# Trunk layer: SSD and short-convolution mixer, cross-attention, gated FFN, normalisation

A Trainium2 kernel in Tile, and a series of changes to it. Each change is traced through the code, then its result is given.

The kernel streams weight chunks over the SP queue into `raw` tiles, splits each into a high and a low F32R part, and multiplies them on PE into PSUM accumulators from the pools `acc` and `msc`. PE and SP run in code order under `manual_schedule`, while ready work on the other engines may be reordered. Each `unit` multiplies its chunks and, after its first part, calls `step()`, which advances a list of generator processes that scale, transpose and post-process finished columns. Shared units of the input projection compute one chunk of two columns with seven products through four extra `msc` tiles that `in_post` combines; they make no step, and `settle` flushes delayed PSUM reads before them. Data dependencies on tiles are tracked, and a tile takes its slot at its first write, in code order within its tag.

## The inputs

The reference program's inputs, by name, type and shape:

~~~text
x: float32 [1, 256, 2048]
mem: float32 [1, 256, 2048]
norm_mix: float32 [1, 2048]
w_in: float32 [1, 2048, 11296]
ssd_conv_w: float32 [1, 4, 3072]
ssd_conv_b: float32 [1, 3072]
dt_bias: float32 [1, 32]
a_log: float32 [1, 32]
d_skip: float32 [1, 32]
ssd_norm: float32 [1, 2048]
sc_conv_w: float32 [1, 3, 2048]
sc_norm: float32 [1, 2048]
w_out: float32 [1, 4096, 2048]
mem_norm: float32 [2048]
norm_xa: float32 [1, 2048]
w_q: float32 [1, 2048, 512]
w_k: float32 [1, 2048, 512]
w_v: float32 [1, 2048, 512]
w_o: float32 [1, 512, 2048]
norm_ffn: float32 [1, 2048]
w_gate: float32 [1, 2048, 5632]
w_up: float32 [1, 2048, 5632]
w_down: float32 [1, 5632, 2048]
norm_final: float32 [2048]
~~~

## The kernel

This version passes the check below. Parts that the changes do not touch are left out, as marked.

~~~python
import concourse.bass as bass
import concourse.tile as tile
from concourse import mybir
F32 = mybir.dt.float32
F32R = mybir.dt.float32r
AF = mybir.ActivationFunctionType
ALU = mybir.AluOpType
PSUM = bass.MemoryType.PSUM
DRAM = bass.MemoryType.DRAM
T = 256
D = 2048
KT = D // 128
FF = 5632
FT = FF // 128
FN = FF // 512
SEVEN = {n: 3 if n < 10 else 2 for n in range(1, 11)}
IN_SEVEN = {2: 3, 4: 2, 8: 2, 10: 2, 12: 2, 14: 2, 16: 2, 18: 2, 20: 2}
OUT_GAPS = (2, 5, 4, 5)
GAPS = {0: (2, 4, 5, 4, 5, 4), 2: (2, 3, 2, 3, 2, 3, 2, 3)}
H = 32
EPS = 1e-5
NEG = -3.0e38
XSCALE = 128.0 ** -0.5
_W = [("nmix", 16), ("nmem", 16), ("nxa", 16), ("nffn", 16),
      ("nssd", 16), ("nsc", 16), ("cw", 96), ("cb", 24), ("sw", 48),
      ("dsk", 16), ("dtb", 32), ("alog", 32)]
VOFF, _o = {}, 0
for _n, _k in _W:
    VOFF[_n] = _o
    _o += _k
NV = _o
ZT, XT, BT, CT = 0, 16, 32, 36
SCOL = {"scu": 5152, "scb": 7200, "scc": 9248}
def mixer_groups():
    o = []
    for g in range(4):
        o += [("B", BT + g, g), ("C", CT + g, g)]
        z = [("z", ZT + t, t) for t in range(4 * g, 4 * g + 4)]
        x = [("xs", XT + t, t) for t in range(4 * g, 4 * g + 4)]
        o += z[0:2] + x[0:2] + z[2:4] + x[2:4]
    ssd = [o[i:i + 4] for i in range(0, 40, 4)]
    sc = [(k, n) for n in range(4) for k in ("scc", "scu", "scb")]
    return sc[0:2] + ssd[0:2] + [a for p in zip(sc[2:10], ssd[2:10]) for a in p] + sc[10:]
def out_order():
    late = (6, 7, 14, 15)
    return ([(n, c) for n in range(2) for c in range(KT) if c not in late] + [(n, c) for n in range(2) for c in late])
def in_units():
    o = []
    for n in range(2, 22, 2):
        g, u = [[("in", n + i, c) for c in range(KT // 2)] for i in range(2)]
        k = g[1:] + u[1:] if n in IN_SEVEN else g + u
        plain = [[(a,) for a in k[i:i + 2]] for i in range(0, len(k), 2)]
        k = IN_SEVEN.get(n, 0)
        o += plain[:k] + ([[(g[0], u[0])]] if k else []) + plain[k:]
    return o
def ffn_units():
    o = [[((m, 0, c),)] for h in range(2) for m in "gu" for c in range(4 * h, 4 * h + 4)]
    for n in range(1, FN):
        if n in SEVEN:
            plan = {2: ("g2 g3 g4 u2 u3 u4", "g5 g6 g7 u5 u6 u7"),
                    3: ("g3 g4 u3", "g5 u4 g6", "g7 u5 u6 u7")}[SEVEN[n]]
            for q, rest in enumerate(plan):
                o.append([(("g", n, q), ("u", n, q))])
                k = [(a[0], n, int(a[1])) for a in rest.split()]
                o += [[(a,) for a in k[i:i + 2]] for i in range(0, len(k), 2)]
        else:
            o += [[((m, n, c),), ((m, n, c + 1),)] for m in "gu" for c in range(0, KT // 2, 2)]
    return o
def down_units():
    o = []
    for n in (0, 2):
        q = len(GAPS[n])
        plain = [("d", n + i, c) for i in range(2) for c in range(q, FT // 2)]
        tail = 2 if n == 0 else 4
        for c, k in enumerate(GAPS[n]):
            o += [[(a,) for a in plain[i:min(i + 2, k)]] for i in range(0, k, 2)]
            del plain[:k]
            o.append([(("d", n, c), ("d", n + 1, c))])
        o += [[(a,) for a in plain[i:min(i + 2, len(plain) - tail)]] for i in range(0, len(plain) - tail, 2)]
        o.append([(a,) for a in plain[-tail:]])
    return o
def out_units():
    o, q = [], len(OUT_GAPS)
    plain = [("wo", n, c) for n in (2, 3) for c in range(q, KT)]
    for c, k in enumerate(OUT_GAPS):
        o += [[(a,) for a in plain[i:min(i + 2, k)]] for i in range(0, k, 2)]
        del plain[:k]
        o.append([(("wo", 2, c), ("wo", 3, c))])
    return o + [[(a,) for a in plain[i:i + 2]] for i in range(0, len(plain), 2)]
def order_of(units):
    return [k for u in units for part in u for k in part]
# ... lines 92 to 101 left out
def trunk(tc, wst, vecs, xp, xtp, mp, mtp, wdt_in, nfin, outp):
# ... lines 103 to 110 left out
    with ExitStack() as ctx:
        E = ctx.enter_context
        cp = E(tc.tile_pool(name="const", bufs=1))
        rawp = E(tc.tile_pool(name="raw", bufs=6))
        hip = E(tc.tile_pool(name="hi", bufs=4))
        lop = E(tc.tile_pool(name="lo", bufs=4))
        sp = E(tc.tile_pool(name="slots", bufs=63))
        tp = E(tc.tile_pool(name="tmp", bufs=8))
        gtp = E(tc.tile_pool(name="gate", bufs=4))
        bp = E(tc.tile_pool(name="blocks", bufs=2))
        fp = E(tc.tile_pool(name="feat", bufs=3))
        accp = E(tc.tile_pool(name="acc", bufs=4, space=PSUM))
        mscp = E(tc.tile_pool(name="msc", bufs=4, space=PSUM))
        drp = E(tc.tile_pool(name="scr", bufs=1, space=DRAM))
        E(tc.manual_schedule(engines={mybir.EngineType.PE, mybir.EngineType.SP}))
        cnt = [0]
        def nm(s):
            cnt[0] += 1
            return f"{s}{cnt[0]}"
        def slot(shape=(128, 512), dt=F32):
            return sp.tile(list(shape), dt, tag="s", name=nm("s"))
        def tmp(shape=(128, T)):
            return tp.tile(list(shape), F32, tag="t", name=nm("t"))
        def acc():
            return accp.tile([128, 512], F32, tag="a", name=nm("a"))
        def msc():
            return mscp.tile([128, 512], F32, tag="m", name=nm("m"))
# ... lines 138 to 146 left out
        def load_to(n):
            while nload[0] < min(n, len(plan)):
# ... lines 149 to 152 left out
                r = rawp.tile([128, 1024], F32, tag="r", name=nm("r"))
# ... lines 154 to 160 left out
        def pair_sums(key, u):
            g = held.pop(key)
            a, b = slice(0, 512), slice(512, 1024)
            f = bp.tile([128, 1024], F32, tag="b", name=nm("b"))
# ... lines 165 to 174 left out
        def split_to(n):
            while nsplit[0] < min(n, len(plan)):
# ... lines 177 to 183 left out
                h = hip.tile([128, 1024], F32R, tag="h", name=nm("h"))
                l = lop.tile([128, 1024], F32R, tag="l", name=nm("l"))
# ... lines 186 to 193 left out
        vec = cp.tile([128, NV], F32, name="vec")
        def v(name, i):
            return vec[:, VOFF[name] + i:VOFF[name] + i + 1]
        def hilo_scaled(src, gain):
            a = slot(dt=F32R)
            act(a[:, 0:T], src, AF.Identity, scale=gain)
            stt(a[:, T:], src, gain, a[:, 0:T].bitcast(F32), ALU.mult, ALU.subtract)
            return a
        def hilo(src):
            a = slot(dt=F32R)
            nc.scalar.copy(a[:, 0:T], src)
            tt(a[:, T:], src, a[:, 0:T].bitcast(F32), ALU.subtract)
            return a
# ... lines 207 to 213 left out
        def small(name):
            return cp.tile([128, 2], F32, tag=name, name=nm(name), bufs=4)
# ... lines 216 to 227 left out
        def inv_rms(e, n):
            r = small("rr")
            with tc.high_priority():
                ts(e, e, 1.0 / n, EPS, ALU.mult, ALU.add)
                gtt(r, e, half[:, 0:2], op=ALU.pow)
            return r
        def bcast(r):
            ps = msc()
            for tb in range(2):
                nc.tensor.transpose(ps[:, tb * 128:tb * 128 + 128],
                                    r[:, tb:tb + 1].to_broadcast([128, 128]), ident)
            return ps
        def tok_mm(ps, key, blocks, tbs, start, stop, ks=(0, 1)):
            h, l = fin(key)
            for i in ks:
                w = slice(i * 512, i * 512 + 512)
                for tb in tbs:
                    ah, al = blocks(i, tb)
                    first = start if isinstance(start, bool) else tb in start
                    mm(ps[tb], ah, h[:, w], start=first and i == ks[0], stop=False)
                    mm(ps[tb], al, h[:, w], start=False, stop=False)
            for i in ks:
                for tb in tbs:
                    mm(ps[tb], blocks(i, tb)[0], l[:, i * 512:i * 512 + 512], start=False, stop=stop and i == ks[-1])
        def side_blocks(tiles, k0):
            def blocks(i, tb):
                a = tiles[k0 + i]
                hi, lo = a if isinstance(a, tuple) else (a[:, 0:T], a[:, T:])
                return hi[:, tb * 128:tb * 128 + 128], lo[:, tb * 128:tb * 128 + 128]
            return blocks
        def turn_blocks(src):
            t = bp.tile([128, 1024], F32, tag="b", name=nm("b"))
            for tb in range(2):
                nc.vector.transpose(t[:, tb * 512:tb * 512 + 512], src[tb])
            return t
        def scaled(accs, r, adds=None):
            o = [slot() for _ in range(2)]
            for tb in range(2):
                src = accs[tb]
                if adds is not None:
                    c, op = adds[tb]
                    tt(o[tb], src, c, op)
                    src = o[tb]
                act(o[tb], src, AF.Identity, scale=r[:, tb:tb + 1])
            return o
        def put(t):
            w = drp.tile([2, 128, 512], F32, tag="w", name=nm("w"), bufs=2)
            nc.sync.dma_start(w.rearrange("t p k -> p t k"), t.rearrange("p (t k) -> p t k", t=2))
            return w
        def get(w):
            d = fp.tile([128, 1024], F32, tag="f", name=nm("f"))
            nc.sync.dma_start(d.rearrange("p (x c) -> p x c", x=8),
                              w.rearrange("t (a i) (b c) -> (i b) (t a) c", a=4, b=4))
            return d.rearrange("p (x f j) -> p f x j", x=8, f=4)
        now = [0]
        procs = []
        ready = {}
        def step():
            alive = []
            cur = list(procs)
            procs.clear()
            for p in cur:
                try:
                    next(p)
                    alive.append(p)
                except StopIteration:
                    pass
            procs[:0] = alive
        pending = []
        def later(f):
            pending.append(f)
            yield
            if f in pending:
                pending.remove(f)
                f()
        def settle():
            while pending:
                pending.pop(0)()
        def done(k):
            ready[k] = now[0]
        def is_ready(k):
            return ready.get(k, 1 << 30) < now[0]
        AHEAD = 6
        def unit(parts, post=None, steps=True):
            first = [index[k] for k in parts[0][0]]
            last = max([index[k] for ks, _ in parts for k in ks])
            load_to(last + AHEAD - 1)
            split_to(last + 1)
            for i, (ks, fn) in enumerate(parts):
                fn()
                if i == 0:
                    if steps:
                        step()
                    split_to(last + 3)
            load_to(last + AHEAD)
            if post is not None:
                procs.extend(post if isinstance(post, list) else [post])
            now[0] += 1
        def fin(key):
            i = index[key]
            return his[i], los.get(i)
        U = cp.tile([128, T], F32, name="U")
        ident = cp.tile([128, 128], F32, name="ident")
        half = cp.tile([128, 8], F32, name="half")
        c0 = VOFF["nmix"] + 16
        wdt = slot()
        mraw, xraw = {}, {}
        def load_pair(src, dst, i):
            t = slot()
            nc.sync.dma_start(t, src[i])
            dst[i] = t
        xraw[0] = slot()
        nc.sync.dma_start(xraw[0][:, 0:T], xp[0][:, 0:T])
# ... lines 341 to 344 left out
        def load_tok(i):
            t = slot()
            nc.sync.dma_start(t, xtp[i // 4][:, (i % 4) * 512:(i % 4) * 512 + 512])
            xtok[i] = t
        def ahead_of(i, f):
            before.setdefault(i, []).append(f)
# ... lines 351 to 368 left out
        scales = {}
        def prep_x(kt):
            xn[kt] = hilo_scaled(xraw[kt // 2][:, (kt % 2) * T:(kt % 2) * T + T], v("nmix", kt))
        def prep_mem(kt):
            mh[kt] = hilo_scaled(mraw[kt // 2][:, (kt % 2) * T:(kt % 2) * T + T], v("nmem", kt))
        def until(u):
            while now[0] < u:
                yield
        def scales_of(name, tok, load):
            s = cp.tile([128, 2, 4], F32, name=name + "s")
# ... lines 379 to 392 left out
            scales[name] = cp.tile([128, 2], F32, name=name + "r")
            nc.vector.tensor_copy(scales[name], r)
        mtok = {}
        def load_mtok(i):
            t = slot()
            nc.sync.dma_start(t, mtp[i // 4][:, (i % 4) * 512:(i % 4) * 512 + 512])
            mtok[i] = t
        def x_scales():
            yield from until(6)
            yield from scales_of("x", xtok, None)
        def mem_scales():
            yield from until(60)
            yield from scales_of("mem", mtok, load_mtok)
        dtn = cp.tile([128, 2, H], F32, name="dtn")
        nacs = cp.tile([128, 2, H], F32, name="nacs")
        scr = drp.tile([H, 384], F32, name="acsT")
        def dt_proc():
# ... lines 410 to 422 left out
            with tc.high_priority():
# ... lines 424 to 437 left out
                tt(s, s, e, ALU.mult)
                s2 = tmp((128, 2, H))
                tt(s2, s, s, ALU.mult)
                p = tmp((128, 2, H))
                ts(p, s2, 1.0 / 17, None, ALU.mult)
                for c in (15, 13, 11, 9, 7, 5, 3):
                    stt(p, p, 1.0 / c, s2, ALU.add, ALU.mult)
                stt(p, p, 1.0, s, ALU.add, ALU.mult)
                ts(d, d, 0.0, None, ALU.max)
                stt(dtn, p, 2.0, d, ALU.mult, ALU.add)
                adt = tmp((128, 2, H))
                stt(adt, dtn, -1.0, na.unsqueeze(1).to_broadcast([128, 2, H]), ALU.mult, ALU.mult)
            done("dt")
            yield
            yield
            yield
            ps = msc()
            mm(ps[:, 0:H], U[:, 0:128], adt[:, 0, :], start=True, stop=True)
            mm(ps[:, H:2 * H], U[:, 128:], adt[:, 0, :], start=True, stop=False)
            mm(ps[:, H:2 * H], U[:, 0:128], adt[:, 1, :], start=False, stop=True)
            pt = msc()
            mm(pt[0:H, 0:T], adt[:, 0, :], U, start=True, stop=False)
            mm(pt[0:H, 128:T], adt[:, 1, :], U[:, 0:128], start=False, stop=True)
            act(nacs, ps[:, 0:2 * H].rearrange("p (b c) -> p b c", b=2), AF.Identity, scale=-1.0)
            at = slot()
            nc.scalar.copy(at[0:H, 0:T], pt[0:H, 0:T])
            nc.scalar.copy(at[0:H, T:384], pt[0:H, 128:T])
            nc.scalar.dma_start(scr, at[0:H, 0:384])
            yield from decay(0)
        procs.append(x_scales())
        procs.append(dt_proc())
        procs.append(mem_scales())
        posts = {}
        groups = mixer_groups()
        def group_post(n, accs):
            t = turn_blocks(scaled(accs, scales["x"], in_corr.pop(n, None)))
            yield
            w = put(t)
            yield
            d = get(w)
            yield
            if isinstance(groups[n], tuple):
                yield from posts[groups[n][0]](groups[n][1], d)
                return
            for f, (kind, _, j) in enumerate(groups[n]):
                p = posts[kind](j, d[:, f])
                if next(p, 0) is None:
                    procs.append(p)
                if f < 3 and not (kind == "xs" and j % 2 == 0):
                    yield
        def after(k, p):
            for _ in range(k):
                yield
            yield from p
        in_corr = {}
        shared, seven_a = {}, {}
        corr = {}
        def token_sums(key, parts, wide=False):
            xy = fp.tile([128, 1024], F32, tag="f", name=nm("f"))
            w = 512 // len(parts)
            for i, (hi, lo) in enumerate(parts):
                tt(xy[:, i * w:i * w + w], hi.bitcast(F32), lo.bitcast(F32), ALU.add)
            a11, a21, a12, a22, *o = [xy[:, i * 128:i * 128 + 128] for i in range(8)]
            tt(o[0], a21, a22, ALU.subtract)
            tt(o[1], a11, o[0], ALU.subtract)
            tt(o[2], a21, a11, ALU.subtract)
            tt(o[3], a12, o[1], ALU.subtract)
            seven_a[key] = []
            if wide:
                h, l = slot(dt=F32R), slot(dt=F32R)
                nc.scalar.copy(h, xy[:, 512:])
                tt(l, xy[:, 512:], h.bitcast(F32), ALU.subtract)
                seven_a[key] = [(h[:, j * 128:j * 128 + 128], l[:, j * 128:j * 128 + 128]) for j in range(4)]
                return
            for i in range(2):
                h, l = [tp.tile([128, T], F32R, tag="t", name=nm("t")) for _ in range(2)]
                y = xy[:, 512 + i * T:512 + i * T + T]
                nc.scalar.copy(h, y)
                tt(l, y, h.bitcast(F32), ALU.subtract)
                seven_a[key] += [(h[:, j * 128:j * 128 + 128], l[:, j * 128:j * 128 + 128]) for j in range(2)]
        def seven_mm(part, raw, sa, g, u, p, start, stop):
            gh, gl = fin(part[0])
            uh, ul = fin(part[1])
            t1, t2, t4 = pair_parts.pop(part[0])
            a, b = slice(0, 512), slice(512, 1024)
            for group in (((p[0], raw(0, 0), (gh[:, a], gl[:, a])), (g[0], raw(1, 0), (gh[:, b], gl[:, b]))),
                          ((p[3], sa[2], (uh[:, a], ul[:, a])), (p[1], sa[0], t1)),
                          ((p[2], sa[1], t2), (g[1], raw(1, 1), t4), (u[0], sa[3], (uh[:, b], ul[:, b])))):
                for ps, (ah, al), (bh, bl) in group:
                    mm(ps, ah, bh, start=any(ps is q for q in start), stop=False)
                    mm(ps, al, bh, start=False, stop=False)
                for ps, (ah, al), (bh, bl) in group:
                    mm(ps, ah, bl, start=False, stop=any(ps is q for q in stop))
        def first_unit(kt):
            def part(key, o, ps):
                tok_mm(ps, key, side_blocks(xn, kt - o), (0, 1), kt == 0, kt == KT - 1, (o,))
            def loads():
                if kt + 2 < KT:
                    prep_x(kt + 2)
            if kt == 0:
                unit([([("a0",)], lambda: (part(("a0",), 0, first[0]), loads())),
                      ([("b0",)], lambda: part(("b0",), 0, first[1]))])
            else:
                key = ("ab", kt)
                unit([([key], lambda: (part(key, 0, first[0]), part(key, 1, first[1]), loads()))],
                     [group_post(0, first[0]), after(2, group_post(1, first[1]))] if kt == KT - 1 else None)
        first = [[f(), f()] for f in (acc, msc)]
        with tc.manual_schedule(engines={mybir.EngineType.Activation, mybir.EngineType.DVE}):
            prep_x(0)
            split_to(1)
            split_to(2)
            prep_x(1)
        for kt in range(KT):
            first_unit(kt)
            if kt == 10:
                c = 0
                token_sums(("in", c), [(xn[2 * c + k][:, 0:T], xn[2 * c + k][:, T:]) for k in range(2)], True)
        ys = {}
        decs = {}
        def decay(g):
            h0 = 8 * g
            full, part = [], []
            decs[g] = full, part
            for i in range(4):
                t = slot()
                nc.scalar.dma_start(t.rearrange("p (h l) -> p h l", h=2),
                                  scr[h0 + 2 * i:h0 + 2 * i + 2, 0:T].unsqueeze(0).to_broadcast([128, 2, T]))
                full.append(t)
                if i % 2 == 0:
                    t = slot()
                    k = h0 + 2 * i
                    nc.scalar.dma_start(t.rearrange("p (h l) -> p h l", h=4),
                                      scr[k:k + 4, T:384].unsqueeze(0).to_broadcast([128, 4, 128]))
                    part.append(t)
            for i in range(4):
                t = full[i].rearrange("p (h l) -> p h l", h=2)
                nc.gpsimd.affine_select(out=t[:, :, 0:128], in_=t[:, :, 0:128], pattern=[[0, 2], [1, 128]],
                                        compare_op=ALU.is_ge, fill=NEG, base=0, channel_multiplier=-1)
                if i % 2 == 0:
                    t = part[i // 2].rearrange("p (h l) -> p h l", h=4)
                    nc.gpsimd.affine_select(out=t, in_=t, pattern=[[0, 4], [1, 128]],
                                            compare_op=ALU.is_ge, fill=NEG, base=0, channel_multiplier=-1)
            yield
            yield
            for i in range(4):
                yield
                for h in range(2):
                    b = nacs[:, :, h0 + 2 * i + h]
                    t = full[i][:, h * T:h * T + T]
                    act(t, t, AF.Exp, bias=b[:, 0:1])
                    t = part[i // 2][:, (i % 2) * T + h * 128:(i % 2) * T + h * 128 + 128]
                    act(t, t, AF.Exp, bias=b[:, 1:2])
                done(("dec", g, i))
        cbs = {}
        bct = {}
        def runs(a):
            return a.rearrange("p (x j) -> p x j", x=8)
        def conv_post(src, ct, dst, key):
            u = tmp()
            nc.scalar.copy(runs(u), src)
# ... lines 598 to 604 left out
        def b_post(g, src):
            bct[g] = slot()
            conv_post(src, 16 + g, bct[g][:, 0:T], ("B", g))
            return
            yield
        def c_post(g, src):
# ... lines 611 to 613 left out
            yield
            cb = msc()
            bt, ct = bct[g][:, 0:T], bct[g][:, T:]
            mm(cb[:, 0:T], bt[:, 0:128], ct, start=True, stop=True)
# ... lines 618 to 621 left out
            for i in range(4):
                yield
                while not is_ready(("dec", g, i)):
                    yield
                t = full[i].rearrange("p (h l) -> p h l", h=2)
                tt(t, t, cs[:, 0:T].unsqueeze(1).to_broadcast([128, 2, T]), ALU.mult)
                t = part[i // 2][:, (i % 2) * T:(i % 2) * T + T].rearrange("p (h l) -> p h l", h=2)
                tt(t, t, cs[:, T:384].unsqueeze(1).to_broadcast([128, 2, 128]), ALU.mult)
                done(("S", g, i))
        yzs = {}
        def xs_post(g, j, src):
            t = 4 * g + j
            xs = slot()
            conv_post(src, t, xs[:, 0:T], ("xs", t))
            yield
            yield
            yield
            pt = msc()
            for tb in range(2):
                nc.tensor.transpose(pt[:, tb * 128:tb * 128 + 128], xs[:, tb * 128:tb * 128 + 128], ident)
            xd = xs[:, T:].rearrange("p (b h f) -> p b h f", b=2, h=2)
            yield from later(lambda: tt(
                xd, pt[:, 0:T].rearrange("p (b h f) -> p b h f", b=2, h=2),
                dtn[:, :, 2 * t:2 * t + 2].unsqueeze(3).to_broadcast([128, 2, 2, 64]), ALU.mult))
            done(("xd", t))
            yield
            while not is_ready(("S", g, j | 1)):
                yield
            yield
            full, part = decs[g]
            yp = msc()
            f = full[j]
            q = part[j // 2]
            qo = (j % 2) * 256
            for i in range(2):
                mm(yp[64 * i:64 * i + 64, 0:T], xd[:, 0, i, :], f[:, i * T:i * T + T], start=True, stop=False)
            for i in range(2):
                mm(yp[64 * i:64 * i + 64, 128:T], xd[:, 1, i, :], q[:, qo + i * 128:qo + i * 128 + 128],
                   start=False, stop=True)
            yz = xs[:, 0:T]
            yield from later(lambda: stt(yz, xs[:, 0:T], v("dsk", t), yp[:, 0:T], ALU.mult, ALU.add))
            while not is_ready(("z", t)):
                yield
            tt(yz, yz, szs[t], ALU.mult)
            yzs[t] = yz
            if g not in sst:
                sst[g] = slot()[:, 0:T]
                act(sst[g], yz, AF.Square)
            else:
                sq = tmp()
                act(sq, yz, AF.Square)
                tt(sst[g], sst[g], sq, ALU.add)
            done(("yz", t))
            if j == 3:
                yield
                yield from norm_group([(yzs[4 * g + i], v("nssd", 4 * g + i), 4 * g + i) for i in range(4)],
                                      lambda a: feature_sums([a]), sst[g], 512, ("ssd", g))
        def norm_group(items, sums, sq, n, key):
            r = inv_rms(sums(sq), n)
            yield
            yield
            rb = bcast(r)
            normed = []
            def scale():
                for src, gain, dst in items:
                    y = tmp()
                    stt(y, src, gain, rb[:, 0:T], ALU.mult, ALU.mult)
                    normed.append((y, dst))
            yield from later(scale)
            for y, dst in normed:
                a = hilo(y)
                ys[dst] = a[:, 0:T], a[:, T:]
                if dst % 2:
                    yield
            done(key)
        sst = {}
        szs = {}
        def z_post(t, src):
            sz = slot()[:, 0:T]
            act(runs(sz), src, AF.Silu)
            szs[t] = sz
            done(("z", t))
            return
            yield
        scc, scv = {}, {}
        def pair(a):
            return a, a.rearrange("p (f x j) -> p f x j", f=2, x=8)
        def scc_post(n, src):
            scc[n] = src
            return
            yield
        def scu_post(n, src):
            c = scc.pop(n)
            scv[n] = [slot() for _ in range(2)]
            for i in range(2):
                u, ur = pair(gtp.tile([128, 512], F32, tag="g", name=nm("u")))
                tt(ur, src[:, 2 * i:2 * i + 2], c[:, 2 * i:2 * i + 2], ALU.mult)
                yield
                for f in range(2):
# ... lines 721 to 723 left out
                    for k in (1, 0):
                        d = 2 - k
                        stt(a[:, d:], b[:, 0:T - d], v("sw", 3 * j + k), a[:, d:], ALU.mult, ALU.add)
                yield
        def scb_post(n, src):
            sq = []
            for i in range(2):
                a, ar = pair(scv[n][i])
                tt(ar, ar, src[:, 2 * i:2 * i + 2], ALU.mult)
                q = gtp.tile([128, 512], F32, tag="g", name=nm("q"))
                act(q, a, AF.Square)
                sq.append(q)
            yield
            tt(sq[0], sq[0], sq[1], ALU.add)
            s = tmp()
            tt(s, sq[0][:, 0:T], sq[0][:, T:], ALU.add)
            t = tmp()
            nc.vector.transpose(t, s)
            e = cp.tile([128, 8], F32, tag="ge", name=nm("ge"), bufs=2)
            nc.vector.tensor_reduce(e, runs(t), axis=mybir.AxisListType.X, op=ALU.add)
            ts(e, e, 1.0 / 128, EPS, ALU.mult, ALU.add)
            r = cp.tile([128, 8], F32, tag="gr", name=nm("gr"), bufs=2)
            gtt(r, e, half, op=ALU.pow)
            yield
            rb = tmp()
            nc.vector.transpose(runs(rb), r.unsqueeze(2).to_broadcast([128, 8, 32]))
            for i in range(2):
                y = gtp.tile([128, 512], F32, tag="g", name=nm("y"))
                for f in range(2):
                    c = slice(f * T, f * T + T)
                    stt(y[:, c], scv[n][i][:, c], v("nsc", 4 * n + 2 * i + f), rb, ALU.mult, ALU.mult)
                hi, lo = slot(dt=F32R), slot(dt=F32R)
                nc.scalar.copy(hi, y)
                tt(lo, y, hi.bitcast(F32), ALU.subtract)
                for f in range(2):
                    c = slice(f * T, f * T + T)
                    ys[16 + 4 * n + 2 * i + f] = hi[:, c], lo[:, c]
                yield
        posts.update({"B": b_post, "C": c_post, "z": z_post, "scc": scc_post, "scu": scu_post, "scb": scb_post,
                      "xs": lambda t, src: xs_post(t // 4, t % 4, src)})
        def in_post(n, p):
            c11, c21, c12, c22 = [slot() for _ in range(4)]
            nc.scalar.copy(c11, p[0])
            tt(c22, p[2], c11, ALU.subtract)
            tt(c12, p[1], c22, ALU.add)
            tt(c21, p[3], c22, ALU.add)
            tt(c22, p[1], c21, ALU.add)
            in_corr[n] = (c11, ALU.add), (c21, ALU.subtract)
            in_corr[n + 1] = (c12, ALU.add), (c22, ALU.add)
        iaccs, begun_i = {}, set()
        def in_mm(part):
            _, n, c = part[0]
            if len(part) == 2:
                g, u, p = iaccs[n], iaccs[n + 1], shared["in", n]
                begins = [(g[0], (n, 0)), (g[1], (n, 1)), (u[0], (n + 1, 0))]
                seven_mm(part, side_blocks(xn, 2 * c), seven_a["in", c], g, u, p,
                         p + [q for q, k in begins if k not in begun_i], p)
                begun_i.update(k for _, k in begins)
                return
            start = tuple(tb for tb in range(2) if (n, tb) not in begun_i)
            begun_i.update([(n, 0), (n, 1)])
            tok_mm(iaccs[n], part[0], side_blocks(xn, 2 * c), (0, 1), start, c == KT // 2 - 1)
        for parts in in_units():
            keys = [k for part in parts for k in part]
            for _, n, c in keys:
                if n not in iaccs:
                    iaccs[n] = [acc(), acc()]
                if c == 1:
                    for one in [] if isinstance(groups[n], tuple) else groups[n]:
                        if one[0] == "B" and one[2] > 0:
                            procs.append(decay(one[2]))
            _, n, c = keys[-1]
            quiet = len(parts[0]) == 2
            if quiet:
                settle()
                shared["in", n - 1] = [msc() for _ in range(4)]
            post = [group_post(k[1], iaccs[k[1]]) for k in keys if k[2] == KT // 2 - 1]
            unit([(list(part), lambda part=part: in_mm(part)) for part in parts], None, not quiet)
            for q in post:
                next(q)
                procs.append(q)
            if len(parts[0]) == 2:
                in_post(n - 1, shared["in", n - 1])
        res = [[None] * 4 for _ in range(2)]
        def load_res(tb, n):
            res[tb][n] = slot()
            nc.sync.dma_start(res[tb][n], xtp[tb][:, n * 512:n * 512 + 512])
        for n in range(4):
            for tb in range(2):
                ahead_of(index[("wo", n, 10 + 2 * tb)], lambda tb=tb, n=n: load_res(tb, n))
        def add_to_res(n, accs, sums):
            for tb in range(2):
                h = res[tb][n]
                tt(h, accs[tb], h, ALU.add)
                j = gtp.tile([128, 512], F32, tag="g", name=nm("j"))
                act(j, h, AF.Square, accum_out=sums[:, tb, n:n + 1])
        def gained(src, gain, t):
            a = slot(dt=F32R)
            hi, lo = a[:, 0:T], a[:, T:]
            if len(src.shape) == 3:
                hi, lo = [o.rearrange("p (x j) -> p x j", x=8) for o in (hi, lo)]
            act(hi, src, AF.Identity, scale=v(gain, t))
            stt(lo, src, v(gain, t), hi.bitcast(F32), ALU.mult, ALU.subtract)
            return a
        def wait(k):
            for _ in range(k):
                yield
        def to_features(n, gain, dst, steps=(1, 1, 1)):
            if steps is None:
                for i in range(2):
                    ps = msc()
                    for f in (2 * i, 2 * i + 1):
                        for tb in range(2):
# ... lines 837 to 841 left out
            t = turn_blocks([res[tb][n] for tb in range(2)])
            yield from wait(steps[0])
            w = put(t)
            yield from wait(steps[1])
            d = get(w)
            yield from wait(steps[2])
            for f in range(4):
                dst[4 * n + f] = gained(d[:, f], gain, 4 * n + f)
        def token_scale(name, sums, factor=None):
# ... lines 851 to 854 left out
            out = cp.tile([128, 2], F32, name=name)
            ts(out, r, 1.0 if factor is None else factor, None, ALU.mult)
            return out
        def p_post(n, p, first=None):
            x, y = [fp.tile([128, 1024], F32, tag="f", name=nm("f")) for _ in range(2)]
# ... lines 860 to 876 left out
        h1s = cp.tile([128, 2, 4], F32, name="h1s")
        xa = {}
        def wo_post(n, accs):
            add_to_res(n, accs, h1s)
            if n == 0:
# ... lines 882 to 885 left out
        def mem_pair(p):
            load_pair(mp, mraw, p)
            procs.append(after(1, mem_post(p)))
        def mem_post(p):
            for kt in (2 * p, 2 * p + 1):
                prep_mem(kt)
            mraw.pop(p)
            return
            yield
# ... lines 895 to 903 left out
        def side_parts(tiles, c):
            o = [tiles[2 * c + k] for k in range(2)]
            return [a if isinstance(a, tuple) else (a[:, 0:T], a[:, T:]) for a in o]
        def columns_mm(part, accs, blocks, begun, last, sums):
            m, n, c = part[0]
            if len(part) == 2:
# ... lines 910 to 920 left out
        for i, parts in enumerate(units_o):
# ... lines 922 to 938 left out
            unit([(list(part), lambda part=part: columns_mm(
                part, waccs, side_blocks(ys, 2 * part[0][2]), begun_o, part[0][2] == len(OUT_GAPS) - 1,
                part[0] == ("wo", 3, KT - 1))) for part in parts], post or None)
        def heads(accs, r, dst, steps=(1, 1, 1)):
            t = turn_blocks(scaled(accs, r))
            yield from wait(steps[0])
            w = put(t)
            yield from wait(steps[1])
            d = get(w)
            yield from wait(steps[2])
            with tc.high_priority():
                for i in range(2):
# ... lines 951 to 964 left out
            def last_mm(tb):
                for k in (last, last + 1):
                    tok_mm(accs, (m, k), side_blocks(tiles, 2 * k), (tb,), False, k == last + 1)
# ... lines 968 to 971 left out
        def head(a, h):
            return a[h // 2][:, (h % 2) * T:(h % 2) * T + T]
        def scores(h):
# ... lines 975 to 978 left out
            mx = cp.tile([128, 2], F32, tag="mx", name=nm("mx"), bufs=2)
# ... lines 980 to 983 left out
            sm = cp.tile([128, 2], F32, tag="sm", name=nm("sm"), bufs=2)
# ... lines 985 to 1003 left out
        def values(h):
            op = msc()
            for mb in range(2):
                mm(op[:, 0:T], Vs[mb][:, h * 128:h * 128 + 128], pts[h][:, mb * T:mb * T + T],
                   start=mb == 0, stop=mb == 1)
            os_[h] = hilo(op[:, 0:T])
        h2g = {}
        h2s = cp.tile([128, 2, 4], F32, name="h2s")
        ff = {}
        parked = drp.tile([2, 4, 128, 512], F32, name="parked")
        def park(n):
            yield from wait(12)
            for tb in range(2):
                nc.sync.dma_start(parked[tb, n], res[tb][n])
                yield
        def unpark(tb, n):
            res[tb][n] = slot()
            nc.sync.dma_start(res[tb][n], parked[tb, n])
        for n in range(4):
            for tb in range(2):
                ahead_of(index[("d", 0, 10 + 2 * n + tb)], lambda tb=tb, n=n: unpark(tb, n))
        def o_post(n, accs):
            add_to_res(n, accs, h2s)
            if n == 3:
# ... lines 1028 to 1033 left out
        def v_mm(k):
            unit([([("v", k)], lambda: tok_mm(vacc, ("v", k), side_blocks(mh, 2 * k), (0, 1), k == 0, False))])
        def ahead(key, n=2):
            load_to(index[key] + AHEAD)
            split_to(index[key] + n)
# ... lines 1039 to 1071 left out
        def whole(m, n, tb, ps):
            if n not in SEVEN:
                return ps
            c, op = corr[n][m, tb]
            tt(c, ps, c, op)
            return c
        def g_post(n, accs):
            while "r" not in ff:
                yield
            gate[n] = []
            for tb in range(2):
                s = gtp.tile([128, 512], F32, tag="g", name=nm("g"))
                act(s, whole("g", n, tb, accs[tb]), AF.Silu, scale=ff["r"][:, tb:tb + 1])
                gate[n].append(s)
        def u_post(n, accs):
            while n not in gate:
                yield
# ... lines 1089 to 1135 left out
        ss = cp.tile([128, 2, 5], F32, name="ss")
        pre = cp.tile([128, 2], F32, name="pre")
        fr = cp.tile([128, 2], F32, name="fr")
        gain = []
        def load_gain(n):
            t = slot()
            nc.sync.dma_start(t, nfin[n:n + 1, :].to_broadcast([128, 512]))
            gain.append(t)
        for n in range(4):
            before.setdefault(index[("d", 0, 9 + 2 * n)], []).append(lambda n=n: load_gain(n))
        def d_evac(n, tb, ps):
            h = res[tb][n]
            tt(h, ps, h, ALU.add)
            j = gtp.tile([128, 512], F32, tag="g", name=nm("j"))
            act(j, h, AF.Square, accum_out=ss[:, tb, n:n + 1])
            tt(h, h, gain[n], ALU.mult)
        def d_post(n, accs):
            for tb in range(2):
                d_evac(n, tb, accs[tb])
# ... lines 1155 to 1159 left out
        def d_sums(tb, ps):
            h, j = res[tb][3], gtp.tile([128, 512], F32, tag="g", name=nm("j"))
            for i in range(2):
                c = slice(i * T, i * T + T)
                tt(h[:, c], ps[:, c], h[:, c], ALU.add)
                act(j[:, c], h[:, c], AF.Square, accum_out=ss[:, tb, 3 + i:4 + i])
        def d_scale(tb):
            r = fr[:, tb:tb + 1]
            stt(r, ss[:, tb, 3:4], 1.0 / D, pre[:, tb:tb + 1], ALU.mult, ALU.add)
            stt(r, ss[:, tb, 4:5], 1.0 / D, r, ALU.mult, ALU.add)
            gtt(r, r, half[:, 0:1], op=ALU.pow)
        def d_out(tb):
            r = fr[:, tb:tb + 1]
            def store(q, n):
                q.dma_start(outp[tb][:, n * 512:n * 512 + 512], res[tb][n])
# ... lines 1175 to 1184 left out
        def d_last(tb, ps):
            engines = {mybir.EngineType.Activation, mybir.EngineType.DVE, mybir.EngineType.Pool}
            with tc.manual_schedule(engines=engines):
                d_sums(tb, ps)
                d_scale(tb)
                d_out(tb)
        def d_blocks(key):
            hi, lo = gs[key[2]]
            def blocks(i, tb):
                o = slice(i * T + tb * 128, i * T + tb * 128 + 128)
                return hi[:, o], lo[:, o]
            return blocks
        def d_mm(ps, key, tbs, start, stop):
            tok_mm(ps, key, d_blocks(key), tbs, start, stop)
# ... lines 1199 to 1257 left out
def _pairs(a):
    import numpy as np
    return np.ascontiguousarray(a.T.reshape(8, 2, 128, T).transpose(0, 2, 1, 3).reshape(8, 128, 512))
def _turned(a):
    import numpy as np
    n, rest = a.shape[0] // 512, a.shape[1:]
    return np.moveaxis(a.reshape((n, 4, 4, 32) + rest), 1, 3).reshape((n * 512,) + rest)
def _rest_turned(a):
    import numpy as np
    return np.concatenate([a[:512], _turned(a[512:])])
def _to_turn(a):
    import numpy as np
    n, rest = a.shape[0] // 512, a.shape[1:]
    return np.moveaxis(a.reshape((n, 4, 32, 4) + rest), 3, 1).reshape((n * 512,) + rest)
def _quads(a):
    n, rest = a.shape[0] // 512, a.shape[1:]
    return a.reshape((n, 4, 4, 32) + rest).swapaxes(1, 2).reshape((n * 512,) + rest)
def _sc_quads(a):
    import numpy as np
    return np.concatenate([a[:2048], _quads(a[2048:])])
def _cols(a):
    import numpy as np
    a = np.asarray(a)
    n = a.shape[0] // 128
    return a.reshape(n, 128, -1).transpose(1, 0, 2).reshape(128, -1)
# ... lines 1283 to 1339 left out
def build(nc, shapes):
    aps = [nc.dram_tensor(n, s, F32, kind="ExternalInput").ap() for n, s in shapes.items()]
    out = nc.dram_tensor("out_0_dram", (2, 128, D), F32, kind="ExternalOutput").ap()
    with tile.TileContext(nc) as tc:
        trunk(tc, *aps, out)
# ... lines 1345 to 1355 left out
~~~

## The check

Each version is built for the chip and then run in the instruction-level simulator with its race detector on. The run must end, and the outputs must be finite and agree with the reference within bounds. A version can fail by a data race (a PSUM bank conflict among them), a semaphore race, a deadlock, NaN or inf, wrong values, a read of memory that it has not written, or a refusal by the build. The simulator fills memory that was never written with NaN and refuses most reads of bytes that still belong to an earlier tile. Tile gives a tile its slot at its first write; tiles of one tag take their slots in the order in which the code first writes them, while other ready work may be reordered; a deadlock over slots is found when the kernel is built.

## Change 1, to the kernel above

~~~diff
--- before.py
+++ after.py
@@ -14,7 +14,7 @@
 FT = FF // 128
 FN = FF // 512
 SEVEN = {n: 3 if n < 10 else 2 for n in range(1, 11)}
-IN_SEVEN = {2: 3, 4: 2, 8: 2, 10: 2, 12: 2, 14: 2, 16: 2, 18: 2, 20: 2}
+IN_SEVEN = (2, 4, 8, 10, 12, 14, 16, 18, 20)
 OUT_GAPS = (2, 5, 4, 5)
 GAPS = {0: (2, 4, 5, 4, 5, 4), 2: (2, 3, 2, 3, 2, 3, 2, 3)}
 H = 32
@@ -50,8 +50,7 @@
         g, u = [[("in", n + i, c) for c in range(KT // 2)] for i in range(2)]
         k = g[1:] + u[1:] if n in IN_SEVEN else g + u
         plain = [[(a,) for a in k[i:i + 2]] for i in range(0, len(k), 2)]
-        k = IN_SEVEN.get(n, 0)
-        o += plain[:k] + ([[(g[0], u[0])]] if k else []) + plain[k:]
+        o += plain[:2] + ([[(g[0], u[0])]] if n in IN_SEVEN else []) + plain[2:]
     return o
 def ffn_units():
     o = [[((m, 0, c),)] for h in range(2) for m in "gu" for c in range(4 * h, 4 * h + 4)]
@@ -293,16 +292,6 @@
                 except StopIteration:
                     pass
             procs[:0] = alive
-        pending = []
-        def later(f):
-            pending.append(f)
-            yield
-            if f in pending:
-                pending.remove(f)
-                f()
-        def settle():
-            while pending:
-                pending.pop(0)()
         def done(k):
             ready[k] = now[0]
         def is_ready(k):
@@ -639,10 +628,10 @@
             pt = msc()
             for tb in range(2):
                 nc.tensor.transpose(pt[:, tb * 128:tb * 128 + 128], xs[:, tb * 128:tb * 128 + 128], ident)
+            yield
             xd = xs[:, T:].rearrange("p (b h f) -> p b h f", b=2, h=2)
-            yield from later(lambda: tt(
-                xd, pt[:, 0:T].rearrange("p (b h f) -> p b h f", b=2, h=2),
-                dtn[:, :, 2 * t:2 * t + 2].unsqueeze(3).to_broadcast([128, 2, 2, 64]), ALU.mult))
+            tt(xd, pt[:, 0:T].rearrange("p (b h f) -> p b h f", b=2, h=2),
+               dtn[:, :, 2 * t:2 * t + 2].unsqueeze(3).to_broadcast([128, 2, 2, 64]), ALU.mult)
             done(("xd", t))
             yield
             while not is_ready(("S", g, j | 1)):
@@ -658,8 +647,9 @@
             for i in range(2):
                 mm(yp[64 * i:64 * i + 64, 128:T], xd[:, 1, i, :], q[:, qo + i * 128:qo + i * 128 + 128],
                    start=False, stop=True)
+            yield
             yz = xs[:, 0:T]
-            yield from later(lambda: stt(yz, xs[:, 0:T], v("dsk", t), yp[:, 0:T], ALU.mult, ALU.add))
+            stt(yz, xs[:, 0:T], v("dsk", t), yp[:, 0:T], ALU.mult, ALU.add)
             while not is_ready(("z", t)):
                 yield
             tt(yz, yz, szs[t], ALU.mult)
@@ -681,13 +671,12 @@
             yield
             yield
             rb = bcast(r)
+            yield
             normed = []
-            def scale():
-                for src, gain, dst in items:
-                    y = tmp()
-                    stt(y, src, gain, rb[:, 0:T], ALU.mult, ALU.mult)
-                    normed.append((y, dst))
-            yield from later(scale)
+            for src, gain, dst in items:
+                y = tmp()
+                stt(y, src, gain, rb[:, 0:T], ALU.mult, ALU.mult)
+                normed.append((y, dst))
             for y, dst in normed:
                 a = hilo(y)
                 ys[dst] = a[:, 0:T], a[:, T:]
@@ -795,7 +784,6 @@
             _, n, c = keys[-1]
             quiet = len(parts[0]) == 2
             if quiet:
-                settle()
                 shared["in", n - 1] = [msc() for _ in range(4)]
             post = [group_post(k[1], iaccs[k[1]]) for k in keys if k[2] == KT // 2 - 1]
             unit([(list(part), lambda part=part: in_mm(part)) for part in parts], None, not quiet)
~~~

The change drops `later` and `settle`, so reads of `pt`, `yp` and `rb` follow a plain `yield`, and places every shared unit after two plain units. Two things are to be checked: whether the reads of `pt`, `yp` and `rb` can run before a shared unit needs their `msc` slots, and whether `scaled` can release `first[1]` without waiting on `in_post` of columns 2 and 3.

The read of `pt` writes `xs[:, T:]` and the read of `yp` writes `xs[:, 0:T]`, both in a slot that `xs` already holds. The reads of `rb` write `tmp` tiles, a tag that `seven_mm` and `in_post` never take. No `xs` column exists before `groups[3]`, so none of the three is live at the shared unit of columns 2 and 3.

`first[1]` holds two of the four `msc` slots. `after(2, group_post(1, first[1]))` yields in the steps of the two plain units. The shared unit makes no step, so `in_post` is written next and `scaled` on `first[1]` only in the following plain unit.

In `seven_mm`, `p[0]` and `p[3]` take the last two slots. `nc.scalar.copy(c11, p[0])` frees one for `p[1]`. Then `p[2]` waits. `p[1]` and `p[3]` are read together with `c22`, which is first written from `p[2]`. `first[1]` is read into the `slot()` tiles `o`, which follow `c22` in tag "s". So `p[2]` waits for `first[1]`, that for `o`, `o` for `c22`, and `c22` for `p[2]`: a deadlock.

Verdict: it deadlocks.

Result: the version deadlocked.

~~~text
DeadlockException: Deadlock detected!
Tile h163_771 (needed by I-773, InstTensorCopy from kernel.py::188) is waiting for a slot of tag 'h' of pool 'hi' (bufs=4); all of that tag's slots are held by h137_678, h147_725, h149_729, h161_767.
Tile m144_700 (needed by I-716, InstMatmult from kernel.py::516) is waiting for a slot of tag 'm' of pool 'msc' (bufs=4); all of that tag's slots are held by m12_126, m13_127, m143_699, m145_701.
If the tiles on a line above must be live at the same time, raise bufs= for their tag or give some of them another tag.
  line 1339, in kernel: build(nc, {n: a.shape for n, a in arrays.items()})
  line 1331, in build: with tile.TileContext(nc) as tc:
~~~

## Change 2, to the kernel above

~~~diff
--- before.py
+++ after.py
@@ -639,10 +639,10 @@
             pt = msc()
             for tb in range(2):
                 nc.tensor.transpose(pt[:, tb * 128:tb * 128 + 128], xs[:, tb * 128:tb * 128 + 128], ident)
+            yield
             xd = xs[:, T:].rearrange("p (b h f) -> p b h f", b=2, h=2)
-            yield from later(lambda: tt(
-                xd, pt[:, 0:T].rearrange("p (b h f) -> p b h f", b=2, h=2),
-                dtn[:, :, 2 * t:2 * t + 2].unsqueeze(3).to_broadcast([128, 2, 2, 64]), ALU.mult))
+            tt(xd, pt[:, 0:T].rearrange("p (b h f) -> p b h f", b=2, h=2),
+               dtn[:, :, 2 * t:2 * t + 2].unsqueeze(3).to_broadcast([128, 2, 2, 64]), ALU.mult)
             done(("xd", t))
             yield
             while not is_ready(("S", g, j | 1)):
~~~

The change takes the multiply that writes `xd` from `pt` out of `later`, so it is written after a plain `yield` and `settle` no longer flushes it. Two things are to be checked: whether that read of `pt` can run without waiting on the shared unit's four `msc` tiles, and whether `xd` is written before the `yp` matmuls read it.

`pt` is filled by two transposes on PE, which runs in code order, so they end ahead of any later `seven_mm`. The moved `tt` reads `pt` and `dtn`, a tile of pool `const`, and writes `xd`, which is `xs[:, T:]`. The transposes already read `xs[:, 0:T]`, so `xs` has its slot and the `tt` first-writes no tile. When a shared unit skips the step, the `tt` stands after `in_post` in the code, but it queues behind no `slot()` tile. It is ready when the transposes end and may be reordered ahead, so `pt` gives its slot back while the shared tiles wait. `settle` still flushes the reads of `yp` and `rb`, and the three plain units of column 2 write `scaled` on `first[1]` before the shared unit.

The generator writes the `tt`, then `done(("xd", t))`, then yields at least twice before the `mm` into `yp` that takes `xd[:, 0, i, :]`. The tracked read-after-write on `xs[:, T:]` makes those matmuls wait for the `tt`.

Verdict: it passes the check.

Result: the version passed the check.

## Change 3, on top of change 2

~~~diff
--- before.py
+++ after.py
@@ -14,7 +14,7 @@
 FT = FF // 128
 FN = FF // 512
 SEVEN = {n: 3 if n < 10 else 2 for n in range(1, 11)}
-IN_SEVEN = {2: 3, 4: 2, 8: 2, 10: 2, 12: 2, 14: 2, 16: 2, 18: 2, 20: 2}
+IN_SEVEN = range(2,10,2)
 OUT_GAPS = (2, 5, 4, 5)
 GAPS = {0: (2, 4, 5, 4, 5, 4), 2: (2, 3, 2, 3, 2, 3, 2, 3)}
 H = 32
@@ -48,10 +48,12 @@
     o = []
     for n in range(2, 22, 2):
         g, u = [[("in", n + i, c) for c in range(KT // 2)] for i in range(2)]
-        k = g[1:] + u[1:] if n in IN_SEVEN else g + u
-        plain = [[(a,) for a in k[i:i + 2]] for i in range(0, len(k), 2)]
-        k = IN_SEVEN.get(n, 0)
-        o += plain[:k] + ([[(g[0], u[0])]] if k else []) + plain[k:]
+        if n in IN_SEVEN:
+            o += [[(g[0], u[0])], [(g[2],)], [(g[1], u[1])]]
+            k = g[3:] + u[2:]
+        else:
+            k = g + u
+        o += [[(a,) for a in k[i:i + 2]] for i in range(0, len(k), 2)]
     return o
 def ffn_units():
     o = [[((m, 0, c),)] for h in range(2) for m in "gu" for c in range(4 * h, 4 * h + 4)]
@@ -293,16 +295,6 @@
                 except StopIteration:
                     pass
             procs[:0] = alive
-        pending = []
-        def later(f):
-            pending.append(f)
-            yield
-            if f in pending:
-                pending.remove(f)
-                f()
-        def settle():
-            while pending:
-                pending.pop(0)()
         def done(k):
             ready[k] = now[0]
         def is_ready(k):
@@ -549,8 +541,8 @@
             prep_x(1)
         for kt in range(KT):
             first_unit(kt)
-            if kt == 10:
-                c = 0
+            if kt in (8, 10):
+                c = kt // 2 - 4
                 token_sums(("in", c), [(xn[2 * c + k][:, 0:T], xn[2 * c + k][:, T:]) for k in range(2)], True)
         ys = {}
         decs = {}
@@ -658,8 +650,9 @@
             for i in range(2):
                 mm(yp[64 * i:64 * i + 64, 128:T], xd[:, 1, i, :], q[:, qo + i * 128:qo + i * 128 + 128],
                    start=False, stop=True)
+            yield
             yz = xs[:, 0:T]
-            yield from later(lambda: stt(yz, xs[:, 0:T], v("dsk", t), yp[:, 0:T], ALU.mult, ALU.add))
+            stt(yz, xs[:, 0:T], v("dsk", t), yp[:, 0:T], ALU.mult, ALU.add)
             while not is_ready(("z", t)):
                 yield
             tt(yz, yz, szs[t], ALU.mult)
@@ -681,14 +674,10 @@
             yield
             yield
             rb = bcast(r)
-            normed = []
-            def scale():
-                for src, gain, dst in items:
-                    y = tmp()
-                    stt(y, src, gain, rb[:, 0:T], ALU.mult, ALU.mult)
-                    normed.append((y, dst))
-            yield from later(scale)
-            for y, dst in normed:
+            yield
+            for src, gain, dst in items:
+                y = tmp()
+                stt(y, src, gain, rb[:, 0:T], ALU.mult, ALU.mult)
                 a = hilo(y)
                 ys[dst] = a[:, 0:T], a[:, T:]
                 if dst % 2:
@@ -762,47 +751,42 @@
         posts.update({"B": b_post, "C": c_post, "z": z_post, "scc": scc_post, "scu": scu_post, "scb": scb_post,
                       "xs": lambda t, src: xs_post(t // 4, t % 4, src)})
         def in_post(n, p):
-            c11, c21, c12, c22 = [slot() for _ in range(4)]
+            c11, c22, c12 = [slot() for _ in range(3)]
             nc.scalar.copy(c11, p[0])
             tt(c22, p[2], c11, ALU.subtract)
             tt(c12, p[1], c22, ALU.add)
-            tt(c21, p[3], c22, ALU.add)
-            tt(c22, p[1], c21, ALU.add)
-            in_corr[n] = (c11, ALU.add), (c21, ALU.subtract)
+            tt(c22, p[3], c22, ALU.add)
+            in_corr[n] = (c11, ALU.add), (c22, ALU.subtract)
             in_corr[n + 1] = (c12, ALU.add), (c22, ALU.add)
-        iaccs, begun_i = {}, set()
+        iaccs = {}
         def in_mm(part):
             _, n, c = part[0]
             if len(part) == 2:
                 g, u, p = iaccs[n], iaccs[n + 1], shared["in", n]
-                begins = [(g[0], (n, 0)), (g[1], (n, 1)), (u[0], (n + 1, 0))]
                 seven_mm(part, side_blocks(xn, 2 * c), seven_a["in", c], g, u, p,
-                         p + [q for q, k in begins if k not in begun_i], p)
-                begun_i.update(k for _, k in begins)
+                         p + [g[0], g[1], u[0]] if c == 0 else [], p if c == 1 else [])
                 return
-            start = tuple(tb for tb in range(2) if (n, tb) not in begun_i)
-            begun_i.update([(n, 0), (n, 1)])
-            tok_mm(iaccs[n], part[0], side_blocks(xn, 2 * c), (0, 1), start, c == KT // 2 - 1)
+            tok_mm(iaccs[n], part[0], side_blocks(xn, 2 * c), (0, 1), c == 0, c == KT // 2 - 1)
         for parts in in_units():
             keys = [k for part in parts for k in part]
             for _, n, c in keys:
                 if n not in iaccs:
                     iaccs[n] = [acc(), acc()]
-                if c == 1:
+                    if len(parts[0]) == 2 and n % 2:
+                        q = [msc() for _ in range(3)]
+                        shared["in", n - 1] = [q[0], iaccs[n][1], q[1], q[2]]
+                if c == 2:
                     for one in [] if isinstance(groups[n], tuple) else groups[n]:
                         if one[0] == "B" and one[2] > 0:
                             procs.append(decay(one[2]))
             _, n, c = keys[-1]
-            quiet = len(parts[0]) == 2
-            if quiet:
-                settle()
-                shared["in", n - 1] = [msc() for _ in range(4)]
+            quiet = len(parts[0]) == 2 or len(parts) == 1 and c == 2
             post = [group_post(k[1], iaccs[k[1]]) for k in keys if k[2] == KT // 2 - 1]
             unit([(list(part), lambda part=part: in_mm(part)) for part in parts], None, not quiet)
             for q in post:
                 next(q)
                 procs.append(q)
-            if len(parts[0]) == 2:
+            if len(parts[0]) == 2 and c == 1:
                 in_post(n - 1, shared["in", n - 1])
         res = [[None] * 4 for _ in range(2)]
         def load_res(tb, n):
~~~

The change pairs two chunks per column pair for 2 to 8, opening each column pair, puts `p[1]` in `iaccs[n + 1][1]`, and removes `later` and `settle`. Two things are to be checked: whether `iaccs[n + 1][1]` holds only the `p[1]` sum when `in_post` reads it, and whether `scaled` can release the tiles of `first` without waiting on `in_post`'s slots.

`seven_mm` uses `g[0]`, `g[1]` and `u[0]`, never `u[1]`, so within the shared units `iaccs[n + 1][1]` serves only as `p[1]`. It starts at `c == 0` and adds at `c == 1`. The unit between them, `[(g[2],)]`, writes column `n` alone. Column `n + 1` resumes with `u[2:]` after `in_post` in the code, and the tracked dependency holds those matmuls behind its read. So `iaccs[n + 1][1]` holds only the `p[1]` sum when `in_post` reads it.

The first three units for column 2 are all quiet, so no step runs between the unit of `kt` 15 and `in_post`. `scaled` on `first` is written after `in_post`. In the first shared unit `first[1]` has two `msc` slots, and `p[0]` and `p[3]` take the others. `p[2]` waits. `p[0]` and `p[3]` need the `c == 1` matmuls, which stand behind `p[2]` on PE. `first[1]` is read into `o`, tag "s", behind `c11`, which copies the finished `p[0]`. The circle is `p[2]`, `first[1]`, `o`, `c11`, `p[0]`, `p[2]`.

`g[1]` would be a fifth `acc` tile beside `first[0]`, but its matmul follows that of `p[2]`.

Verdict: it deadlocks.

Result: the version deadlocked.

~~~text
DeadlockException: Deadlock detected!
Tile h141_690 (needed by I-692, InstTensorCopy from kernel.py::191) is waiting for a slot of tag 'h' of pool 'hi' (bufs=4); all of that tag's slots are held by h114_586, h125_622, h127_626, h137_661.
Tile m122_597 (needed by I-613, InstMatmult from kernel.py::519) is waiting for a slot of tag 'm' of pool 'msc' (bufs=4); all of that tag's slots are held by m121_596, m123_598, m12_126, m13_127.
Tile r165_780 (needed by I-781, InstDMACopy from kernel.py::156) is waiting for a slot of tag 'r' of pool 'raw' (bufs=6); all of that tag's slots are held by r124_599, r129_630, r139_665, r140_667, r145_698, r149_707.
If the tiles on a line above must be live at the same time, raise bufs= for their tag or give some of them another tag.
  line 1335, in kernel: build(nc, {n: a.shape for n, a in arrays.items()})
[cut]
~~~

## Change 4, on top of change 2

~~~diff
--- before.py
+++ after.py
@@ -658,8 +658,9 @@
             for i in range(2):
                 mm(yp[64 * i:64 * i + 64, 128:T], xd[:, 1, i, :], q[:, qo + i * 128:qo + i * 128 + 128],
                    start=False, stop=True)
+            yield
             yz = xs[:, 0:T]
-            yield from later(lambda: stt(yz, xs[:, 0:T], v("dsk", t), yp[:, 0:T], ALU.mult, ALU.add))
+            stt(yz, xs[:, 0:T], v("dsk", t), yp[:, 0:T], ALU.mult, ALU.add)
             while not is_ready(("z", t)):
                 yield
             tt(yz, yz, szs[t], ALU.mult)
~~~

The change takes the `stt` that writes `yz` from `yp` out of `later`, so it follows a plain `yield` and `settle` no longer flushes it. Two things are to be checked: whether that `stt` can release `yp` without waiting on a shared unit's `msc` tiles, and whether `yz` is written before the multiply by `szs[t]` reads it.

The `yp` matmuls stand before the `yield`, and PE runs in code order, so they end ahead of a `seven_mm` written later. The moved `stt` reads `xs[:, 0:T]`, `v("dsk", t)` and `yp`, and writes `yz`, which is `xs[:, 0:T]` again. That half was filled before the transposes read it, so the slot of `xs` is held and the `stt` first-writes no tile. If a shared unit falls at the `yield`, the `stt` is written after `in_post`, yet tag "s" order does not bind it. It may be reordered ahead as soon as `yp` is complete. The read of `pt` also writes into `xs`, `settle` still flushes the read of `rb`, and three plain steps precede the first shared unit, so the read of `first[1]` is written before it. Each of these `msc` slots comes back.

In the generator the `stt` is followed by the loop on `is_ready(("z", t))` and then `tt(yz, yz, szs[t], ALU.mult)`. Both touch the same bytes of `xs`, so the tracked dependency makes the multiply wait for the `stt`.

Verdict: it passes the check.

Result: the version passed the check.

## Change 5, to the kernel above

~~~diff
--- before.py
+++ after.py
@@ -681,13 +681,12 @@
             yield
             yield
             rb = bcast(r)
+            yield
             normed = []
-            def scale():
-                for src, gain, dst in items:
-                    y = tmp()
-                    stt(y, src, gain, rb[:, 0:T], ALU.mult, ALU.mult)
-                    normed.append((y, dst))
-            yield from later(scale)
+            for src, gain, dst in items:
+                y = tmp()
+                stt(y, src, gain, rb[:, 0:T], ALU.mult, ALU.mult)
+                normed.append((y, dst))
             for y, dst in normed:
                 a = hilo(y)
                 ys[dst] = a[:, 0:T], a[:, T:]
@@ -795,7 +794,6 @@
             _, n, c = keys[-1]
             quiet = len(parts[0]) == 2
             if quiet:
-                settle()
                 shared["in", n - 1] = [msc() for _ in range(4)]
             post = [group_post(k[1], iaccs[k[1]]) for k in keys if k[2] == KT // 2 - 1]
             unit([(list(part), lambda part=part: in_mm(part)) for part in parts], None, not quiet)
~~~

The change writes the `norm_group` scaling of `rb` after a plain `yield` and no longer calls `settle` before a shared unit. Two things are to be checked: whether the `stt` reads of `rb` can get their `tmp` tiles without waiting on work behind the shared `msc` tiles, and whether callbacks still in `pending` can read `pt` and `yp` before those slots are needed.

`bcast` fills `rb` on PE before the `yield`. A shared unit makes no step, `seven_mm` first-writes PSUM tiles alone, and `in_post` takes four `slot()` tiles, so neither takes a tile of tag "t", which has eight buffers for the four `y`. `rb` also holds just one of the four `msc` slots. `p[0]`, `p[3]` and `p[1]` fit in the other three. The first group of `seven_mm` finishes `p[0]`, `nc.scalar.copy(c11, p[0])` frees it, and `p[2]` takes that slot. The shared unit can end with `rb` unread, so no circle runs through the `stt` reads.

`later` appends `f`, yields, and then itself removes and calls `f`. Without `settle` nothing else empties `pending`, so each `f` runs once, in the next step of its own process. The read of `pt` writes `xs[:, T:]` and the read of `yp` writes `xs[:, 0:T]`, in a slot already held, so both may be reordered ahead of `in_post`. For columns 2 and 3, three plain units write `scaled` on `first[1]` first.

Verdict: it passes the check.

Result: the version passed the check.
